# A change to a kernel

A Trainium2 kernel in raw Bass. Each change is traced through the code before it is run; then its result is given, and at the end why.

## The inputs

From the reference program:

~~~python
D_MODEL = 1024
BATCH = 1
SEQ = 256
DEPTH = 2
DEC_BATCH = 1
DEC_SEQ = 32
PAST_LEN = 128
CHUNK = 64
Q_BLOCK = 128
HEAD_DIM = 64
ROPE_THETA = 10000.0
N_HEADS_A = 4
N_KV_A = 2
WINDOW_A = 128
N_HEADS_B = 4
N_IDX_HEADS = 4
IDX_DIM = 64
TOPK_MAX = 256
N_HEADS_C = 4
N_HEADS_D = 4
Q_LORA = 256
KV_LORA = 128
NOPE_DIM = 64
ROPE_DIM = 32
V_DIM_D = 64
D_MIX = (N_HEADS_A + N_HEADS_B + N_HEADS_C) * HEAD_DIM + N_HEADS_D * V_DIM_D
D_FF = 2816
DN_ALPHA = (2 * DEPTH) ** 0.25
DN_BETA = (8 * DEPTH) ** -0.25
LN_EPS = 1e-5
RMS_EPS = 1e-6
IN_SPLITS = (
    N_HEADS_A * HEAD_DIM, N_KV_A * HEAD_DIM, N_KV_A * HEAD_DIM,
    N_HEADS_B * HEAD_DIM, HEAD_DIM, HEAD_DIM,
    N_IDX_HEADS * IDX_DIM, IDX_DIM, N_IDX_HEADS,
    N_HEADS_C * HEAD_DIM, N_HEADS_C * HEAD_DIM, N_HEADS_C * HEAD_DIM,
    Q_LORA, KV_LORA, ROPE_DIM,
)
D_IN = sum(IN_SPLITS)
kernel_name = 'hybrid_streaming_encoder_step'
_drawn_inputs = setup_inputs
def setup_inputs(seed: int = 0) -> dict:
    key = jax.random.key(seed)
    ks = jax.random.split(key, 24)
    def nrm(k, shape, scale):
        return jax.random.normal(k, shape, jnp.float32) * scale
    win = min(WINDOW_A, PAST_LEN)
    return {
        'x_prompt': nrm(ks[0], (BATCH, SEQ, D_MODEL), 1.0),
        'x_sample': nrm(ks[1], (DEC_BATCH, DEC_SEQ, D_MODEL), 1.0),
        'cache_a_k': nrm(ks[2], (DEPTH, DEC_BATCH, win, N_KV_A, HEAD_DIM), 1.0),
        'cache_a_v': nrm(ks[3], (DEPTH, DEC_BATCH, win, N_KV_A, HEAD_DIM), 1.0),
        'cache_b_k': nrm(ks[4], (DEPTH, DEC_BATCH, PAST_LEN, HEAD_DIM), 1.0),
        'cache_b_v': nrm(ks[5], (DEPTH, DEC_BATCH, PAST_LEN, HEAD_DIM), 1.0),
        'cache_b_kidx': nrm(ks[6], (DEPTH, DEC_BATCH, PAST_LEN, IDX_DIM), 1.0),
        'cache_c_k': nrm(ks[7], (DEPTH, DEC_BATCH, PAST_LEN, N_HEADS_C, HEAD_DIM), 1.0),
        'cache_c_v': nrm(ks[8], (DEPTH, DEC_BATCH, PAST_LEN, N_HEADS_C, HEAD_DIM), 1.0),
        'cache_d_ckv': nrm(ks[9], (DEPTH, DEC_BATCH, PAST_LEN, KV_LORA), 1.0),
        'cache_d_krope': nrm(ks[10], (DEPTH, DEC_BATCH, PAST_LEN, ROPE_DIM), 1.0),
        'ln_g': 1.0 + nrm(ks[11], (DEPTH, 3, D_MODEL), 0.02),
        'ln_b': nrm(ks[12], (DEPTH, 3, D_MODEL), 0.02),
        'ffn_gate': nrm(ks[13], (DEPTH, 2, D_MODEL, D_FF), D_MODEL ** -0.5),
        'ffn_up': nrm(ks[14], (DEPTH, 2, D_MODEL, D_FF), D_MODEL ** -0.5),
        'ffn_down': nrm(ks[15], (DEPTH, 2, D_FF, D_MODEL), DN_BETA * D_FF ** -0.5),
        'w_in': nrm(ks[16], (DEPTH, D_MODEL, D_IN), D_MODEL ** -0.5),
        'attn_sinks': nrm(ks[17], (DEPTH, N_HEADS_A), 0.5),
        'g_cq': 1.0 + nrm(ks[18], (DEPTH, Q_LORA), 0.02),
        'g_ckv': 1.0 + nrm(ks[19], (DEPTH, KV_LORA), 0.02),
        'w_uq': nrm(ks[20], (DEPTH, Q_LORA, N_HEADS_D * (NOPE_DIM + ROPE_DIM)), Q_LORA ** -0.5),
        'w_ukv': nrm(ks[21], (DEPTH, KV_LORA, N_HEADS_D * (NOPE_DIM + V_DIM_D)), KV_LORA ** -0.5),
        'w_o': nrm(ks[22], (DEPTH, D_MIX, D_MODEL), DN_BETA * D_MIX ** -0.5),
    }
def setup_inputs(seed=0):
    import zlib
    import numpy as np
    out = dict(_drawn_inputs(seed))
    spreads = {}
    factors = {'cache_c_k': 4.801,
     'cache_d_krope': 3.36,
     'attn_sinks': 54.134,
     'g_cq': 8.0,
     'g_ckv': 2.867}
    for name, (base, spread) in spreads.items():
        noise = np.random.default_rng([zlib.crc32(name.encode()), seed]).standard_normal(out[name].shape)
        drawn = base * np.exp(spread * noise) if base else spread * noise
        out[name] = __import__('jax').numpy.asarray(drawn.astype(out[name].dtype))
    for name, factor in factors.items():
        out[name] = (out[name] * factor).astype(out[name].dtype)
    return out
~~~

## The kernel

This version passes the check below. Parts that the changes do not touch are left out, as marked.

~~~python
from contextlib import ExitStack
import concourse.bass as bass
from concourse import mybir
ALU = mybir.AluOpType
ACT = mybir.ActivationFunctionType
F32 = mybir.dt.float32
F32R = mybir.dt.float32r
BF16 = mybir.dt.bfloat16
AX_X = mybir.AxisListType.X
P = 128
DEPTH = 2
D_MODEL, D_FF = 1024, 2816
SEQ, DEC, PAST = 256, 32, 128
TOK = SEQ + DEC
KEYS = TOK + PAST
SKEYS = PAST + DEC
KD = D_MODEL // P
KF = D_FF // P
HD = 64
Q_LORA, KV_LORA, ROPE_D = 256, 128, 32
# ... lines 21 to 23 left out
DN_ALPHA = (2 * DEPTH) ** 0.25
LN_EPS, RMS_EPS = 1e-5, 1e-6
HIDE = -1e30
TAKEN = -3e38
CH = 2048
GU_CHUNKS = KF
DOWN_SPLIT = (8, 8, 6)
DOWN_CHUNKS = 4 * len(DOWN_SPLIT)
FFN_CHUNKS = GU_CHUNKS + DOWN_CHUNKS
TM_CHUNKS, FM_CHUNKS = 2, 9
MIX_CHUNKS = TM_CHUNKS + FM_CHUNKS + 1
WO_CHUNKS = 4
FFN0_AT, MIX_AT = 0, FFN_CHUNKS
WO_AT = MIX_AT + MIX_CHUNKS
FFN1_AT = WO_AT + WO_CHUNKS
LAYER_CHUNKS = FFN1_AT + FFN_CHUNKS
TM_AT = MIX_AT + 2
POOL_LOW = tuple(range(WO_AT, FFN1_AT))
NRAW, NSPLIT = 3, 3
TURN, ALONE = 6, 4
TURNS = (GU_CHUNKS - ALONE) // TURN
# ... lines 45 to 51 stand in the diff
    return MIX_AT + i + (TM_CHUNKS if i >= 2 else 0)
def fm_chunk(local):
    return local - MIX_AT - (TM_CHUNKS if local >= TM_AT else 0)
def chunk_width(local):
    for at in (FFN0_AT, FFN1_AT):
        if at + GU_CHUNKS <= local < at + FFN_CHUNKS:
            return DOWN_SPLIT[(local - at - GU_CHUNKS) % 3] * 256
    if TM_AT <= local < TM_AT + TM_CHUNKS:
        return 4 * V_TOK
    if MIX_AT <= local < WO_AT - 1:
        return 8 * P * len(FM_TILES[fm_chunk(local)])
    if local == WO_AT - 1:
        return 2 * 3 * P + 512
    return CH
QI, QB, QA, QC = 0, 2, 4, 6
KI, KB, KA, CKV, KC, KR = 0, 1, 2, 3, 4, 6
FM_TILES = ((0, 1), (2, 3), (4, 5), (6, 7), (8, 9), (10, 11), (12,), (13,), (14,))
TILES, PAIRS = 15, 6
T_QI, T_KK, T_KA, T_KC, T_QC, T_QA, T_CQ, T_CKV, T_QB = 0, 2, 3, 4, 6, 8, 10, 12, 13
ROPES = ((T_QI, QI), (T_KK, None), (T_QA, QA), (T_QB, QB))
ROPED = 5
# ... lines 73 to 84 left out
def encoder_program(nc, weights, x_in, ln_gb, rms_g, sinks, k_cache, v_cache, tables, mats, masks, kr_tables,
                    out_y, out_k, out_ka, out_v, out_vs, out_va):
    ctx = ExitStack()
    with ctx:
# ... lines 89 to 102 left out
        hT, _ = sb("hT", [P, KD, TOK])
# ... lines 104 to 114 left out
        gb, _ = sb("gb", [P, DEPTH, 3, 2, KD])
        rg, _ = sb("rg", [P, DEPTH, 3])
        snk, _ = sb("snk", [P, DEPTH, 9])
# ... lines 118 to 124 left out
        rstd, _ = sb("rstd", [P, TOK])
# ... lines 126 to 135 left out
        minus_mean, e = sb("minus_mean", [P, TOK], offset=e)
# ... lines 137 to 166 left out
        ps = ctx.enter_context(nc.psum_tensor("ps", [P, 8, 512], F32))
# ... lines 168 to 179 left out
        def sem(name):
            return ctx.enter_context(nc.semaphore(name))
# ... lines 182 to 188 left out
        zeros_ready = sem("zeros_ready")
        first_high, first_low = sem("first_high"), sem("first_low")
        second_high, second_low = sem("second_high"), sem("second_low")
        high_ready = sem("high_ready")
        low_ready = sem("low_ready")
        chunk_used = sem("chunk_used")
        x_high_ready, x_low_ready = sem("x_high_ready"), sem("x_low_ready")
        h_ready = sem("h_ready")
        silu_ready, gated_ready = sem("silu_ready"), sem("gated_ready")
        hid_high_ready, hid_low_ready = sem("hid_high_ready"), sem("hid_low_ready")
        tile6_ready = sem("tile6_ready")
        z_ready = sem("z_ready")
        zsq_ready = sem("zsq_ready")
        zsq_added = sem("zsq_added")
        zsum_ready, zsqsum_ready = sem("zsum_ready"), sem("zsqsum_ready")
        all_squares_ready = sem("all_squares_ready")
        mean_ready, stat_ready = sem("mean_ready"), sem("stat_ready")
        zx_high_ready, zx_low_ready = sem("zx_high_ready"), sem("zx_low_ready")
        mean_copied = sem("mean_copied")
        columns_ready, half_low_ready = sem("columns_ready"), sem("half_low_ready")
        early_read, early_scaled = sem("early_read"), sem("early_scaled")
# ... lines 210 to 216 stand in the diff
        swapped, swap_read = sem("swapped"), sem("swap_read")
        rows_turned = [sem(f"rows_turned{parity}") for parity in range(2)]
        roped = sem("roped")
        squares_merged = sem("squares_merged")
        latent_squared, latent_summed = sem("latent_squared"), sem("latent_summed")
        latent_rstd_ready, latent_ready = sem("latent_rstd_ready"), sem("latent_ready")
        latent_high_ready, latent_low_ready = sem("latent_high_ready"), sem("latent_low_ready")
        d_projected = sem("d_projected")
        d_copied = sem("d_copied")
        logits_ready, relu_ready, scored = sem("logits_ready"), sem("relu_ready"), sem("scored")
        topk_done = sem("topk_done")
        scores_ready, max_ready, sink_ready = sem("scores_ready"), sem("max_ready"), sem("sink_ready")
        exp1_ready, exp_ready, probs_ready = sem("exp1_ready"), sem("exp_ready"), sem("probs_ready")
        transposed = sem("transposed")
        t_copied_act, t_copied_dve = sem("t_copied_act"), sem("t_copied_dve")
        c_scores_ready, c_log_ready = sem("c_scores_ready"), sem("c_log_ready")
        softplus_ready = sem("softplus_ready")
        c_high_ready, c_low_ready = sem("c_high_ready"), sem("c_low_ready")
        kr_roped, kr_projected, kr_copied, k_shared = sem("kr_roped"), sem("kr_projected"), sem("kr_copied"), sem("k_shared")
        c_sum_ready, c_weights_ready = sem("c_sum_ready"), sem("c_weights_ready")
        weighted_ready = sem("weighted_ready")
        o_high_ready, o_low_ready = sem("o_high_ready"), sem("o_low_ready")
        part_ready, part_added = sem("part_ready"), sem("part_added")
        wo_ready = sem("wo_ready")
        act_link, dve_link, pe_link, pool_link = sem("act_link"), sem("dve_link"), sem("pe_link"), sem("pool_link")
        def ge(eng, semaphore, value):
            if value > 0:
                eng.wait_ge(semaphore, value)
        def first_part(chunk0, pair):
            return chunk0[:, 4 * P * pair:4 * P * pair + 4 * P]
        def gate_bank(t):
            return 2 if t == 3 else (0, 6, 4)[t % 3]
        def down_bank(q):
            return (6, 4)[q % 2]
        def turned(r):
            return cq_x[:, :, :] if r == 1 else relu_l[:, 0:2 * TOK].rearrange("p (j t) -> p j t", j=2)
# ... lines 253 to 259 stand in the diff
            return sum(sums_whole(m) for m in range(n))
        def squares_added(n, q):
            return 2 * n + q
        def stat_banks(n):
            return ps[:, 2, 0:TOK], ps[:, 3, 0:TOK]
        def next_chunks(n):
            return (n // 3 + (n % 3 == 2)) * LAYER_CHUNKS + (MIX_AT, FFN1_AT, FFN0_AT)[n % 3]
        def early_before(n):
            return EARLY.index(n)
        def by_pool(c):
            return c % LAYER_CHUNKS in POOL_LOW and c > 1
        def landed(c):
            return 16 * (c // NRAW + (c % NRAW > 0))
        def hidden(tensor, t, m):
            if isinstance(m, int):
                return tensor[:, t, :]
            return tensor[:, bass.ds(TURN * m + t, 1), :].rearrange("p o n -> p (o n)")
        def c_parts(h):
            return c_z[:, h, 0:256], c_z[:, h, 288:416], c_z[:, h, 256:288], c_z[0:32, h, 416:448]
        def o_halves(name):
            k = 2 * WO_ROW[name]
            return (oc_high[:, :, :], oc_low[:, :, :]) if name == "C" else (x_high[:, k:k + 2, :], x_low[:, k:k + 2, :])
# ... lines 282 to 286 left out
        def _(sp):
            def load(l, local, m):
# ... lines 289 to 292 left out
                if c >= NRAW:
                    sp.wait_ge(low_ready, TURN * m + (c - NRAW + 1))
                if local in (TM_AT + NRAW, TM_AT + NRAW + 1):
                    sp.wait_ge(v_parts_ready, l + 1)
                sp.dma_start(raw[:, local % NRAW, 0:n], src).then_inc(raw_landed[c % NRAW], 16)
            def turn_rows(l, r):
                sp.wait_ge(proj_copied, TILES * l + ROPES[r][0] + 2)
                if r == 2:
                    sp.wait_ge(scored, 3 * l + 1)
                if r == 3:
                    sp.wait_ge(roped, ROPED * l + 3)
                for b in range(4):
                    other = b + 1 - 2 * (b % 2)
                    sp.dma_start(turned(r)[32 * b:32 * b + 32], rope_x[32 * other:32 * other + 32, r % 2, :, :])\
                        .then_inc(rows_turned[r % 2], 16)
            for pair in range(4):
                sp.dma_start(first_part(raw[:, 0, :], pair), first_part(weights[0, 0], pair)).then_inc(first_landed[pair], 16)
                sp.dma_start(hT[:, 2 * pair:2 * pair + 2, :], x_in[:, 2 * pair:2 * pair + 2, :]).then_inc(x_landed[pair], 16)
            for pair in range(4):
                sp.dma_start(first_part(raw[:, 1, :], pair), first_part(weights[0, 1], pair))\
                    .then_inc(second_landed[pair] if pair < 3 else raw_landed[1], 16)
            for l in range(DEPTH):
                local = 2 * int(l == 0)
                while local < LAYER_CHUNKS:
                    if local in (FFN0_AT + ALONE, FFN1_AT + ALONE):
                        with sp.Fori(0, TURNS) as m:
                            for u in range(TURN):
                                load(l, local + u, m)
                        local += TURNS * TURN
                    else:
                        if local == TM_AT + NRAW:
                            turn_rows(l, 0)
                            turn_rows(l, 1)
                        if local == WO_AT:
                            turn_rows(l, 2)
                        if local == WO_AT + 3:
                            turn_rows(l, 3)
# ... lines 330 to 336 stand in the diff
        def _(pool):
            pool.wait_ge(raw_landed[1], 16)
            for dst, src in ((tab, tables), (mat, mats), (gb, ln_gb), (rg, rms_g), (snk, sinks), (kr_tab, kr_tables)):
                pool.dma_start(dst[:], src).then_inc(const_landed, 16)
            pool.dma_start(msk[:, 0:1024], masks[:, 0:1024]).then_inc(const_landed, 16)
            pool.dma_start(rep_bf[:, :], masks[0:32, 1024:1152]).then_inc(const_landed, 16)
            links = [0]
            def link(ins):
                links[0] += 1
                ins.then_inc(pool_link, 1)
                pool.wait_ge(pool_link, links[0])
            def square_sums(n):
                for q in (1, 2):
                    pool.wait_ge(zsq_ready, 5 * n + q + 1)
                    pool.tensor_tensor(zsqsum[:, :, :], zsqsum[:, :, :], zsq[:, :, :], ALU.add).then_inc(zsq_added, 1)
                    pool.wait_ge(zsq_added, squares_added(n, q))
                link(pool.tensor_tensor(zsqsum[:, 0, :], zsqsum[:, 0, :], zsqsum[:, 1, :], ALU.add))
                pool.wait_ge(zsq_ready, 5 * n + 4)
                pool.tensor_tensor(zsqsum[:, 0, :], zsqsum[:, 0, :], zsq[:, 0, :], ALU.add).then_inc(zsqsum_ready, 1)
            def low(l, local):
                c = l * LAYER_CHUNKS + local
# ... lines 358 to 360 left out
                for i in range(4):
                    n = slice(512 * i, 512 * i + 512)
                    ins = pool.tensor_tensor(wl[:, n], r[:, n], wh[:, n].bitcast(F32), ALU.subtract)
                ins.then_inc(low_ready, 1)
            for l in range(DEPTH):
# ... lines 366 to 391 left out
        def _(pe):
# ... lines 393 to 397 left out
            def three(out, wh, wl, xh, xl, first, last):
                pe.matmul(out, wh, xh, start=first, stop=False, skip_group_check=True)
                pe.matmul(out, wh, xl, start=False, stop=False, skip_group_check=True)
                return pe.matmul(out, wl, xh, start=False, stop=last, skip_group_check=True)
# ... lines 402 to 477 left out
            def stats(n):
                if n == 0:
                    pe.wait_ge(const_landed, 8 * 16)
                first = (0 if n not in EARLY else EARLY_MIX if n % 3 == 1 else EARLY_FFN)
                for k in range(first):
                    early_tile(n, k)
                mean, square = stat_banks(n)
                pe.wait_ge(zsum_ready, n + 1)
                if sums_whole(n):
                    pe.matmul(mean, ones, zsum[:, 0, :], start=True, stop=True).then_inc(mean_ready, 1)
                    pe.wait_ge(all_squares_ready, whole_before(n) + 1)
                    pe.matmul(square, ones, zsqsum[:, 0, :], start=True, stop=True).then_inc(stat_ready, 1)
                    for k in range(first, KD):
# ... lines 491 to 497 left out
                pe.matmul(mean, ones, z[:, 7, :], start=False, stop=True, skip_group_check=True).then_inc(mean_ready, 1)
# ... lines 499 to 503 left out
                if n in EARLY:
                    for k in range(first, KD):
                        early_tile(n, k)
            def center_last():
                for j in range(BY_DVE, KD):
                    out = ps[:, last_bank(j), 0:TOK]
                    pe.matmul(out, ident, z[:, j, :], start=True, stop=False, skip_group_check=True)
                    if j == BY_DVE:
                        pe.wait_ge(mean_copied, len(EARLY) + 1)
                    pe.matmul(out, ident, minus_mean[:, :], start=False, stop=True, skip_group_check=True)\
                        .then_inc(last_centered, 1)
# ... lines 515 to 564 left out
            def masked(parts):
                for out, m in parts:
                    first = [P, 2] + list(m.shape[1:])
                    m = m.rearrange("p (o k) -> p o k", o=1) if len(m.shape) == 2 else \
                        m.rearrange("p (o c) k -> p o c k", o=1)
                    yield out, m.to_broadcast(first)
# ... lines 571 to 594 left out
            def scores_d():
# ... lines 596 to 621 left out
                for pairs, last in ((nope, False), (turned, True)):
                    for lo, hi, keys in ((256, 384, slice(TOK, KEYS)), (384, 416, slice(SEQ, TOK))):
                        for (i, g), (q, k) in zip(slots, pairs):
                            rows = 32 * (2 * g + i)
                            mm = pe.matmul(ps[rows:rows + 32, b0, lo:hi], q[:, SEQ:TOK], k[:, keys],
                                           start=False, stop=last, skip_group_check=True)
                mm.then_inc(scores_ready, 1)
            def bcast(m, n):
                return m.rearrange("p (o k) -> p o k", o=1).to_broadcast([P, n, m.shape[-1]])
# ... lines 631 to 748 left out
            def mixer(l):
# ... lines 750 to 781 left out
                def sample_tokens():
                    pe.wait_ge(h_ready, KD * event)
                    for k in range(KD):
                        w = chunk(TM_AT + k // 4)[0].rearrange("p (k n) -> p k n", k=4)[:, k % 4, :]
                        rows = slice(32 * (k % 4), 32 * (k % 4) + 32)
                        mm = pe.matmul(ps[rows, TM_BANK[2], 0:V_TOK], hT[:, k, SEQ:TOK], w, start=(k < 4), stop=(k >= 4),
# ... lines 788 to 849 left out
                def d_queries(j, bank):
                    for k in range(2):
                        last = three(ps[:, bank, 0:TOK], uqh[:, k, j * P:(j + 1) * P], uql[:, k, j * P:(j + 1) * P],
                                     cq_high[:, k, :], cq_low[:, k, :], k == 0, k == 1)
                    return last
                def d_values(bank):
                    for half in range(2):
# ... lines 857 to 861 left out
                        last = pe.matmul(out, xh, ukl[:, 256:512], start=False, stop=True, skip_group_check=True)
                    return last
# ... lines 864 to 913 left out
            for l in range(DEPTH):
# ... lines 915 to 922 left out
        def _(act):
# ... lines 924 to 929 left out
            def high_until(n):
                while split[0] < min(n, DEPTH * LAYER_CHUNKS):
# ... lines 932 to 939 left out
            def ffn(l, i):
# ... lines 941 to 957 left out
                for t in range(ALONE):
                    if f > 0 and t == 0:
                        act.wait_ge(early_scaled, early_before(3 * l + 2 * i - 1) + 1)
                        act.activation(silu_g[:, 0, :], silu_g[:, 0, :], ACT.Silu, bias=shift[:, 0, 1:2]).then_inc(silu_ready, 1)
# ... lines 962 to 974 left out
            def early_high(n, j):
                if n in EARLY:
                    act.activation(zx_high[:, j, 0:TOK], z[:, j, :], ACT.Copy,
                                   scale=gb[:, n // 3, n % 3, 0, j:j + 1]).then_inc(zx_high_ready, 1)
            def early_columns(n):
                return act.activation(zx_high[:, :, TOK:ZW].rearrange("p k c -> p c k"), gb[:, n // 3, n % 3, :, :], ACT.Copy)
            def square(n, q):
# ... lines 982 to 986 left out
                elif q == 0:
# ... lines 988 to 990 left out
                    if n in EARLY:
# ... lines 992 to 1008 left out
                            high_until(next_chunks(n) + NSPLIT)
                        return
                    act.activation(zsq[:, :, :], z[:, 2 * q:2 * q + 2, :], ACT.Square).then_inc(zsq_ready, 1)
                    early_high(n, 2 * q)
                    early_high(n, 2 * q + 1)
            def norm(n):
                l, which = n // 3, n % 3
                act.wait_ge(mean_ready, n + 1)
                act.activation(msq[:, :], stat_banks(n)[0], ACT.Square, scale=1.0 / D_MODEL).then_inc(msq_ready, 1)
                act.activation(minus_mean[:, :], stat_banks(n)[0], ACT.Copy, scale=-1.0 / D_MODEL).then_inc(mean_copied, 1)
                if n in EARLY:
                    high_until(next_chunks(n) + NSPLIT)
                act.wait_ge(var_ready, n + 1)
                link(act.activation(rstd[:, :], var[:, :], ACT.Ln))
                act.activation(rstd[:, :], rstd[:, :], ACT.Exp, scale=-0.5).then_inc(rstd_ready, 1)
                if n < 3 * DEPTH - 1:
                    for j in range(1, KD):
                        act.wait_ge(norm_ready, KD * n + j + 1)
                        act.activation(x_high[:, j, :], z[:, j, :], ACT.Identity,
                                       bias=gb[:, l, which, 1, j:j + 1]).then_inc(x_high_ready, 1)
                        if which > 0 and j == 4:
                            act.preload_act_table_set("silu_and_others")
# ... lines 1031 to 1036 stand in the diff
                                   bias=gb[:, l, which, 1, j:j + 1]).then_inc(h_ready, 1)
                if n in EARLY and which > 0:
                    high_until(next_chunks(n) + NSPLIT + 2)
            def softmax(l, s, scale):
                b1, b0 = SCORES_AT[s], SCORES_AT[s] + 2
                pr, neg, total = prob[:, s % 2, :], neg_m[:, s % 2, :], sums[:, s % 2, :]
                act.wait_ge(max_ready, 2 * (3 * l + s) + 1)
                for h in range(4):
                    ins = act.activation(pr[:, 512 + 256 * h:768 + 256 * h], ps[:, b1 + h // 2, 256 * (h % 2):256 * (h % 2) + 256],
                                         ACT.Exp, bias=neg[:, h:h + 1], scale=scale, accum_out=total[:, h:h + 1])
                ins.then_inc(exp1_ready, 1)
                act.wait_ge(max_ready, 2 * (3 * l + s + 1))
                for h in range(4):
                    act.activation(pr[:, 128 * h:128 * h + 128], ps[:, b0 + h // 2, 128 * (h % 2):128 * (h % 2) + 128],
                                   ACT.Exp, bias=neg[:, 4 + h:5 + h], scale=scale, accum_out=total[:, 4 + h:5 + h])
                if s == 0:
                    act.wait_ge(sink_ready, l + 1)
                    act.activation(sink_e[:, :], top_s[:, :], ACT.Exp)
                act.activation(pr[:, 1536:1696], ps[:, b0, 256:416], ACT.Exp, bias=neg[:, 8:9], scale=scale,
                               accum_out=total[:, 8:9]).then_inc(exp_ready, 1)
            def copy_t(l, s):
                for g in ((0, 1, 2) if s == 0 else (0, 2)):
# ... lines 1059 to 1066 left out
            def mixer(l):
# ... lines 1068 to 1074 left out
                def copy(dst, t, scale=1.0):
                    finished(t)
                    act.activation(dst, ps[:, tile_bank(t), 0:TOK], ACT.Copy, scale=scale).then_inc(proj_copied, 1)
# ... lines 1078 to 1084 left out
                def latent_rstd(r):
                    act.wait_ge(latent_summed, 2 * l + r + 1)
                    out = (msq, var)[r]
                    link(act.activation(out[:, :], ps[:, r, 0:TOK], ACT.Ln, bias=eps[:, :],
                                        scale=1.0 / (Q_LORA, KV_LORA)[r]))
                    act.activation(out[:, :], out[:, :], ACT.Exp, scale=-0.5).then_inc(latent_rstd_ready, 1)
                z4 = ps[:, 2:6, 0:448]
                act.wait_ge(h_ready, KD * (3 * l + 1))
                act.wait_ge(early_scaled, early_before(3 * l) + 1)
                for j in range(2):
                    act.activation(rope_x[:, 0, j, :], silu_g[:, j, :], ACT.Identity,
                                   bias=shift[:, j, 1:2]).then_inc(proj_copied, 1)
# ... lines 1097 to 1129 left out
                link(act.activation(c_z[:, :, :], c_z[:, :, :], ACT.Exp, scale=-1.0))
                act.activation(c_z[:, :, :], c_z[:, :, :], ACT.Ln, bias=1.0).then_inc(c_log_ready, 1)
# ... lines 1132 to 1191 left out
            for pair in range(4):
# ... lines 1193 to 1196 left out
                for j in (2 * pair, 2 * pair + 1):
                    act.activation(x_high[:, j, :], hT[:, j, :], ACT.Copy).then_inc(x_high_ready, 1)
# ... lines 1199 to 1202 left out
            for l in range(DEPTH):
# ... lines 1204 to 1210 left out
        def _(dve):
# ... lines 1212 to 1217 left out
            def low_until(n):
                while split[0] < min(n, DEPTH * LAYER_CHUNKS):
# ... lines 1220 to 1231 left out
            def low_half(c, half, signal=None):
                if c >= DEPTH * LAYER_CHUNKS:
# ... lines 1234 to 1240 left out
                ins = dve.tensor_tensor(wl, r, wh.bitcast(F32), ALU.subtract)
# ... lines 1242 to 1246 left out
            def ffn(l, i):
# ... lines 1248 to 1252 left out
                def gate(t, m=0):
# ... lines 1254 to 1260 left out
                    dve.scalar_tensor_tensor(out=gated[:, t % 2, :], in0=silu_g[:, t % 2, :], scalar=0.5,
                                             in1=ps[:, gate_bank(t) + 1, 0:TOK], op0=ALU.mult, op1=ALU.mult)\
# ... lines 1263 to 1265 left out
                def early_gate():
# ... lines 1267 to 1270 left out
                    for g, out in ((0, silu_g[:, 0, :]), (1, gated[:, 0, :])):
                        ins = dve.scalar_tensor_tensor(out=out, in0=minus_mean[:, :], scalar=shift[:, g, 0:1],
                                                       in1=ps[:, gate_bank(0) + g, 0:TOK], op0=ALU.mult, op1=ALU.add)
                    ins.then_inc(early_read, 1)
                    dve.wait_ge(early_read, early_before(n) + 1)
                    dve.tensor_tensor(silu_g[:, 0, :], silu_g[:, 0, :], rstd[:, :], ALU.mult).then_inc(early_scaled, 1)
                    dve.tensor_scalar(shift[:, 1, 1:2], shift[:, 1, 1:2], 0.5, None, ALU.mult)
                    link(dve.scalar_tensor_tensor(out=gated[:, 0, :], in0=gated[:, 0, :], scalar=0.5, in1=rstd[:, :],
                                                  op0=ALU.mult, op1=ALU.mult))
                    low_until(base + 2 + NSPLIT)
                    dve.wait_ge(silu_ready, f * KF + 1)
                    dve.scalar_tensor_tensor(out=gated[:, 0, :], in0=gated[:, 0, :], scalar=shift[:, 1, 1:2],
                                             in1=silu_g[:, 0, :], op0=ALU.add, op1=ALU.mult).then_inc(gated_ready, 1)
# ... lines 1284 to 1300 left out
            def residual(n, q, used, after):
                ge(dve, h_ready, KD * n)
# ... lines 1303 to 1308 left out
                for tiles in ((2 * q, 2),) if q < 3 else ((6, 1), (7, 1)):
                    at_, count = tiles
# ... lines 1311 to 1314 left out
                    zt, out = z[:, at_:at_ + count, :], ps[:, bank + at_ % 2:bank + at_ % 2 + count, 0:TOK]
                    if n % 3 == 1:
                        dve.tensor_tensor(zt, zt, out, ALU.add).then_inc(z_ready, 1)
                    else:
                        dve.scalar_tensor_tensor(out=zt, in0=hT[:, at_:at_ + count, :], scalar=DN_ALPHA,
                                                 in1=out, op0=ALU.mult, op1=ALU.add).then_inc(z_ready, 1)
                    if at_ == 6:
                        dve.wait_ge(z_ready, 5 * n + 4)
                        ins = dve.tensor_tensor(zsum[:, 0, :], zsum[:, 0, :], z[:, 6, :], ALU.add)
# ... lines 1324 to 1327 left out
                    if at_ == 7 and sums_whole(n):
                        dve.wait_ge(z_ready, 5 * (n + 1))
                        dve.tensor_tensor(zsum[:, 0, :], zsum[:, 0, :], z[:, 7, :], ALU.add).then_inc(zsum_ready, 1)
                        dve.wait_ge(zsqsum_ready, n + 1)
                        dve.wait_ge(zsq_ready, 5 * (n + 1))
                        dve.tensor_tensor(zsqsum[:, 0, :], zsqsum[:, 0, :], zsq[:, 1, :], ALU.add)\
# ... lines 1334 to 1346 left out
                link(dve.tensor_tensor(zsum[:, :, :], z[:, 0:2, :] if q == 1 else zsum[:, :, :], zq, ALU.add))
                if q == 2:
                    link(dve.tensor_tensor(zsum[:, 0, :], zsum[:, 0, :], zsum[:, 1, :], ALU.add))
                if n % 3 != 1:
                    early_low(n, q)
            def early_columns(n):
                dve.tensor_tensor(zx_low[:, :, TOK:ZW].rearrange("p k c -> p c k"), gb[:, n // 3, n % 3, :, :],
                                  zx_high[:, :, TOK:ZW].rearrange("p k c -> p c k").bitcast(F32), ALU.subtract)
            def early_low(n, q):
                if n not in EARLY:
                    return
                l, which = n // 3, n % 3
                if n == q == 0:
                    dve.wait_ge(const_landed, 8 * 16)
                if q == 0 and which != 1:
                    dve.wait_ge(zx_high_ready, KD * early_before(n) + 1)
                    early_columns(n)
                for j in (2 * q, 2 * q + 1):
                    dve.wait_ge(zx_high_ready, KD * early_before(n) + j + 1)
                    dve.scalar_tensor_tensor(out=zx_low[:, j, 0:TOK], in0=z[:, j, :], scalar=gb[:, l, which, 0, j:j + 1],
                                             in1=zx_high[:, j, 0:TOK].bitcast(F32), op0=ALU.mult,
                                             op1=ALU.subtract).then_inc(zx_low_ready, 1)
            def norm(n):
                l, which = n // 3, n % 3
# ... lines 1371 to 1402 stand in the diff
                    low_half(next_chunks(n) + 2, 0, half_low_ready)
# ... lines 1404 to 1415 stand in the diff
                    center(j)
                    if j > 2:
                        low(j - 2)
                    scale(j)
                    if n in EARLY and j == (3 if which == 0 else 4):
# ... lines 1421 to 1426 stand in the diff
                link(ins)
                dve.wait_ge(values_copied, 3 * (l + 1))
                x = v_tok[:, :, V_R:V_TOK].rearrange("p b (h n) -> p b h n", h=2)
                cos, sin = kr_tab[:, 0, :, :], kr_tab[:, 1, :, :]
                for h in range(2):
                    dve.tensor_tensor(kr_a[:, :, h, :], x[:, :, h, :], cos, ALU.mult)
                for h in range(2):
                    ins = dve.tensor_tensor(kr_b[:, :, h, :], x[:, :, 1 - h, :], sin, ALU.mult)
                link(ins)
                dve.tensor_tensor(kr_t[:, :, 0, :], kr_a[:, :, 0, :], kr_b[:, :, 0, :], ALU.subtract)
                dve.tensor_tensor(kr_t[:, :, 1, :], kr_a[:, :, 1, :], kr_b[:, :, 1, :], ALU.add).then_inc(kr_roped, 1)
            def rope_cos(r):
                return qn[:, :, :] if r == 1 else rope_a[:, :, :]
            def rope_first(l, r):
                dve.wait_ge(proj_copied, TILES * l + ROPES[r][0] + 2)
                link(dve.tensor_tensor(rope_cos(r), rope_x[:, r % 2, :, :],
                                       tab[:, 0, 1:2, :].to_broadcast([P, 2, TOK]), ALU.mult))
            def rope_rest(l, r):
                dve.wait_ge(rows_turned[r % 2], turned_count(l, r))
                link(dve.tensor_tensor(rope_b[:, :, :], turned(r),
                                       tab[:, 1, 1:2, :].to_broadcast([P, 2, TOK]), ALU.mult))
# ... lines 1448 to 1450 left out
                if tile is None:
                    cos = rope_cos(r)
                    dve.tensor_tensor(kT[0:64, KI, 0:TOK], cos[0:64, 0, :], rope_b[0:64, 0, :], ALU.add)
                    dve.tensor_tensor(kT[64:128, KB, 0:TOK], cos[64:128, 0, :], rope_b[64:128, 0, :], ALU.add)
                    ins = dve.tensor_tensor(kT[:, KA, 0:TOK], cos[:, 1, :], rope_b[:, 1, :], ALU.add)
                else:
                    if r >= 2:
                        for g in range(2):
                            rows = slice(64 * g, 64 * g + 64)
                            dve.tensor_tensor(qs[rows, r - 2, 64 * g:64 * g + 64].rearrange("p (i t) -> p i t", i=2),
                                              rope_a[rows, :, SEQ:TOK], rope_b[rows, :, SEQ:TOK], ALU.add)
                    ins = dve.tensor_tensor(qT[:, tile:tile + 2, :], rope_a[:, :, :], rope_b[:, :, :], ALU.add)
                ins.then_inc(roped, 1)
                dve.wait_ge(roped, ROPED * l + r + 1)
            def rope_d(l):
                dve.wait_ge(d_copied, 4 * l + 2)
                link(dve.tensor_tensor(rope_a[:, 0, :], rope_x[:, 0, 0, :], tab[:, 0, 0, :], ALU.mult))
                dve.wait_ge(swapped, l + 1)
                dve.tensor_tensor(rope_b[:, 0, :], ps[:, D_SWAP, 0:TOK], tab[:, 1, 0, :], ALU.mult).then_inc(swap_read, 1)
                dve.wait_ge(swap_read, l + 1)
                dve.tensor_tensor(qd_rot[:, :], rope_a[:, 0, :], rope_b[:, 0, :], ALU.add).then_inc(roped, 1)
            s_blk1, s_rest = score[:, 0:256], score[:, 256:416]
            s_blk0, s_smp = s_rest[64:128, 0:128], s_rest[0:32, :]
            def weigh(l, out, mask, relu, h, b, rows):
                w = v_tok[rows, b, W_I + h:W_I + h + 1]
                if h == 0 and mask is None:
                    link(dve.tensor_scalar(out, relu, w, None, ALU.mult))
                else:
                    link(dve.scalar_tensor_tensor(out=out, in0=relu, scalar=w, in1=mask if h == 0 else out,
                                                  op0=ALU.mult, op1=ALU.add))
# ... lines 1481 to 1500 left out
            def choose(first, last):
                for s in top_rounds[first:last]:
# ... lines 1503 to 1505 left out
                if last == len(top_rounds):
                    for rows, a, s in ((slice(0, P), slice(128, 384), s_blk1), (slice(64, P), slice(0, 128), s_blk0),
                                       (slice(0, 32), slice(384, 544), s_smp)):
                        link(dve.tensor_scalar(hide_b[rows, a], s, TAKEN, HIDE, ALU.not_equal, ALU.mult))
                    dve.sem_inc(topk_done, 1)
            def largest(l, s, scale):
                b1, b0 = SCORES_AT[s], SCORES_AT[s] + 2
                sk, neg = snk[:, l, :], neg_m[:, s % 2, :]
                def bound(cols):
                    if s == 0:
                        link(dve.scalar_tensor_tensor(out=top_s[:, cols], in0=top_s[:, cols], scalar=scale, in1=sk[:, cols],
                                                      op0=ALU.mult, op1=ALU.max))
                        return dve.tensor_scalar(neg[:, cols], top_s[:, cols], -1.0, None, ALU.mult)
                    return dve.tensor_scalar(neg[:, cols], top_s[:, cols], -scale, None, ALU.mult)
# ... lines 1520 to 1526 left out
                if s == 0:
                    dve.wait_ge(max_ready, 2 * (3 * l + s + 1))
                    dve.tensor_tensor(top_s[:, :], sk, neg, ALU.add).then_inc(sink_ready, 1)
            def divide(l, s):
                dve.wait_ge(exp_ready, 3 * l + s + 1)
                if s == 0:
                    link(dve.tensor_tensor(sums[:, 0, :], sums[:, 0, :], sink_e[:, :], ALU.add))
                link(dve.reciprocal(recip[:, :], sums[:, s % 2, :]))
                pr = prob[:, s % 2, :]
                for a, n in ((0, 128), (512, 256)):
                    v = pr[:, a:a + 4 * n].rearrange("p (h k) -> p h k", h=4)
                    r = recip[:, 4 * (a == 0):4 * (a == 0) + 4].rearrange("p (h o) -> p h o", o=1).to_broadcast([P, 4, n])
                    dve.tensor_tensor(v, v, r, ALU.mult)
                dve.tensor_scalar(pr[:, 1536:1696], pr[:, 1536:1696], recip[:, 8:9], None, ALU.mult).then_inc(probs_ready, 1)
# ... lines 1541 to 1557 left out
            def early_queries(l):
# ... lines 1559 to 1561 left out
                for j in range(2):
                    ins = dve.scalar_tensor_tensor(out=silu_g[:, j, :], in0=minus_mean[:, :], scalar=shift[:, j, 0:1],
                                                   in1=ps[:, gate_bank(0) + j, 0:TOK], op0=ALU.mult, op1=ALU.add)
                ins.then_inc(early_read, 1)
                dve.wait_ge(early_read, early_before(n) + 1)
                dve.tensor_tensor(silu_g[:, :, :], silu_g[:, :, :],
                                  rstd[:, :].rearrange("p (o t) -> p o t", o=1).to_broadcast([P, 2, TOK]),
                                  ALU.mult).then_inc(early_scaled, 1)
            def mixer(l):
# ... lines 1571 to 1596 left out
                for half in range(2):
                    heads = slice(2 * half, 2 * half + 2)
                    dve.scalar_tensor_tensor(out=c_z[:, heads, :], in0=ps[:, 2 + 2 * half:4 + 2 * half, 0:448], scalar=0.0,
                                             in1=c_z[:, heads, :], op0=ALU.max, op1=ALU.add).then_inc(softplus_ready, 1)
# ... lines 1601 to 1607 left out
                dve.tensor_tensor(cq_sq[:, 0, :], cq_sq[:, 0, :], cq_sq[:, 1, :], ALU.add).then_inc(squares_merged, 1)
# ... lines 1609 to 1619 left out
                for j in range(2):
                    ins = dve.scalar_tensor_tensor(out=cq_x[:, j, :], in0=cq_x[:, j, :], scalar=rg[:, l, j:j + 1],
                                                   in1=msq[:, :], op0=ALU.mult, op1=ALU.mult)
# ... lines 1623 to 1633 left out
                dve.scalar_tensor_tensor(out=kT[:, CKV, 0:TOK], in0=kT[:, CKV, 0:TOK], scalar=rg[:, l, 2:3],
                                         in1=var[:, :], op0=ALU.mult, op1=ALU.mult).then_inc(latent_ready, 1)
# ... lines 1636 to 1668 left out
            def part(l, q):
# ... lines 1670 to 1675 left out
                dve.scalar_tensor_tensor(out=z[:, 2 * q:2 * q + 2, :], in0=hT[:, 2 * q:2 * q + 2, :], scalar=DN_ALPHA,
                                         in1=ps[:, bank:bank + 2, 0:TOK], op0=ALU.mult, op1=ALU.add)\
# ... lines 1678 to 1682 left out
            for j in range(KD):
# ... lines 1684 to 1693 left out
                dve.tensor_tensor(x_low[:, j, :], hT[:, j, :], x_high[:, j, :].bitcast(F32),
# ... lines 1695 to 1703 left out
            for l in range(DEPTH):
# ... lines 1705 to 1710 left out
def _pack_weights(ins, np):
    w = np.zeros((DEPTH, LAYER_CHUNKS, P, CH), np.float32)
# ... lines 1713 to 1726 left out
    for l in range(DEPTH):
# ... lines 1728 to 1755 left out
def _constants(np, bf16):
# ... lines 1757 to 1761 left out
    for which, half in ((0, 16), (1, 32)):
# ... lines 1763 to 1766 left out
        tab[:, 0, which] = np.cos(ang)
        tab[:, 1, which] = sign * np.sin(ang)
        mats[p, which, np.where(p % (2 * half) < half, p + half, p - half)] = 1.0
# ... lines 1770 to 1791 left out
def kernel(**inputs):
# ... lines 1793 to 1800 left out
    gb = np.stack([ins["ln_g"], ins["ln_b"]], 2).reshape(DEPTH, 3, 2, KD, P).transpose(4, 0, 1, 2, 3)
    rg = np.concatenate([ins["g_cq"], ins["g_ckv"]], 1).reshape(DEPTH, 3, P).transpose(2, 0, 1)
    sink = ins["attn_sinks"]
    sinks = np.concatenate([np.broadcast_to(sink, (P, DEPTH, 4)), np.broadcast_to(sink, (P, DEPTH, 4)),
                            np.repeat(sink, 32, axis=1).T[:, :, None]], 2)
    bk, bi, kr = (ins[n][:, 0].transpose(0, 2, 1) for n in ("cache_b_k", "cache_b_kidx", "cache_d_krope"))
    ka = ins["cache_a_k"][:, 0].reshape(DEPTH, PAST, 128).transpose(0, 2, 1)
    kc = ins["cache_c_k"][:, 0].reshape(DEPTH, PAST, 256).transpose(0, 2, 1)
    k_cache = np.stack([np.tile(bi, (1, 2, 1)), np.tile(bk, (1, 2, 1)), ka, ins["cache_d_ckv"][:, 0].transpose(0, 2, 1),
                        kc[:, 0:128], kc[:, 128:256], np.tile(kr, (1, 4, 1))], 2)
    v_cache = np.concatenate([ins["cache_a_v"][:, 0].reshape(DEPTH, PAST, 128), ins["cache_b_v"][:, 0],
                              ins["cache_c_v"][:, 0].reshape(DEPTH, PAST, 256)], 2)
    arrays = {"weights": _pack_weights(ins, np), "x_in": x, "ln_gb": gb, "rms_g": rg, "sinks": sinks,
              "k_cache": k_cache, "v_cache": v_cache, "tables": tab, "mats": mats, "masks": masks, "kr_tables": kr_tab}
    arrays = {k: np.ascontiguousarray(v) for k, v in arrays.items()}
    outs = {"out_y": (P, KD, TOK), "out_k": (DEPTH, P, 7, TOK), "out_ka": (DEPTH, P, 96),
            "out_v": (DEPTH, P, 2, 448), "out_vs": (DEPTH, 32, 448), "out_va": (DEPTH, 96, 128)}
# ... lines 1818 to 1822 left out
    y = r["out_y"].transpose(1, 0, 2).reshape(D_MODEL, TOK).T
    k = r["out_k"].transpose(0, 3, 2, 1)
    v = np.concatenate([r["out_v"].transpose(0, 2, 1, 3).reshape(DEPTH, SEQ, 448), r["out_vs"]], 1)
    ka_s = np.concatenate([r["out_ka"].transpose(0, 2, 1), k[:, SEQ:, KA]], 1)
    va_s = np.concatenate([r["out_va"], v[:, SEQ:, 0:128]], 1)
    def states(s, a_k, a_v):
        n = s.stop - s.start
        kc_ = k[:, s, KC:KC + 2].reshape(DEPTH, 1, n, 4, 64)
        return (a_k.reshape(DEPTH, 1, 128, 2, 64), a_v.reshape(DEPTH, 1, 128, 2, 64), k[:, None, s, KB, 64:128],
                v[:, None, s, V_B:V_B + 64], k[:, None, s, KI, 0:64], kc_,
                v[:, None, s, V_C:V_C + 256].reshape(DEPTH, 1, n, 4, 64), k[:, None, s, CKV], k[:, None, s, KR, 64:96])
# ... lines 1834 to 1836 left out
~~~

## The check

Each version is built for the chip and then run in the instruction-level simulator with its race detector on. The run must end, and the outputs must be finite and agree with the reference within bounds. A version can fail by a data race, a semaphore race, a deadlock, NaN or inf, wrong values, a read of memory that it has not written, or a refusal by the build. The simulator fills memory that was never written with NaN and refuses most reads of bytes that still belong to an earlier tile.

## Change 1, to the kernel above

~~~diff
--- before.py
+++ after.py
@@ -45,7 +45,7 @@
 assert TURNS * TURN + ALONE == GU_CHUNKS and TURN % NRAW == 0 and TURN % NSPLIT == 0
 EARLY = (0, 1, 2, 3, 4)
 EARLY_FFN, EARLY_MIX = 2, 2
-BY_DVE = 3
+BY_DVE = 4
 ZW = SEQ + DEC + 2
 assert LAYER_CHUNKS % NRAW == 0 and LAYER_CHUNKS % NSPLIT == 0
 def fm_local(i):
@@ -210,7 +210,7 @@
         msq_ready, var_ready = sem("msq_ready"), sem("var_ready")
         rstd_ready = sem("rstd_ready")
         centered, norm_ready = sem("centered"), sem("norm_ready")
-        last_centered = sem("last_centered")
+        last_centered, last_row_ready = sem("last_centered"), sem("last_row_ready")
         values_copied = sem("values_copied")
         v_parts_ready, v_parts_copied, v_added = sem("v_parts_ready"), sem("v_parts_copied"), sem("v_added")
         half_ready, proj_copied = sem("half_ready"), sem("proj_copied")
@@ -253,7 +253,7 @@
         def turned_count(l, r):
             return 4 * 16 * (2 * l + r // 2 + 1)
         def last_bank(j):
-            return (0, 1, 6, 7, 4)[j - BY_DVE]
+            return (0, 1, 6, 7)[j - BY_DVE]
         def sums_whole(n):
             return n in EARLY and n % 3 != 1
         def whole_before(n):
@@ -330,7 +330,9 @@
                         load(l, local, 0)
                         local += 1
             for pair in range(4):
-                sp.wait_ge(h_ready, KD * (3 * DEPTH - 1) + 2 * pair + 2)
+                sp.wait_ge(h_ready, KD * (3 * DEPTH - 1) + min(2 * pair + 2, KD - 1))
+                if pair == 3:
+                    sp.wait_ge(last_row_ready, 1)
                 sp.dma_start(out_y[:, 2 * pair:2 * pair + 2, :], hT[:, 2 * pair:2 * pair + 2, :]).then_inc(y_stored, 16)
             sp.wait_ge(y_stored, 4 * 16)
         @block.gpsimd
@@ -1031,6 +1033,12 @@
                         if j == (3 if which == 0 else 6):
                             high_until(next_chunks(n) + NSPLIT + 1)
                     high_until(next_chunks(n) + NSPLIT + (n in EARLY))
+                if n == 3 * DEPTH - 1:
+                    for j in range(KD - 1):
+                        act.wait_ge(norm_ready, KD * n + j + 1)
+                        act.activation(hT[:, j, :], z[:, j, :], ACT.Identity, bias=gb[:, l, which, 1, j:j + 1],
+                                       scale=gb[:, l, which, 0, j:j + 1]).then_inc(h_ready, 1)
+                    return
                 for j in range(KD):
                     act.wait_ge(norm_ready, KD * n + j + 1)
                     act.activation(hT[:, j, :], z[:, j, :], ACT.Identity,
@@ -1371,32 +1379,31 @@
                 def center(j):
                     dve.tensor_tensor(z[:, j, :], minus_mean[:, :], z[:, j, :], ALU.add).then_inc(centered, 1)
                 def scale(j):
-                    if n in EARLY or j < BY_DVE:
-                        dve.wait_ge(centered, KD * n + j + 1)
-                        x = z[:, j, :]
-                    else:
-                        dve.wait_ge(last_centered, j - BY_DVE + 1)
-                        x = ps[:, last_bank(j), 0:TOK]
-                    dve.scalar_tensor_tensor(out=z[:, j, :], in0=x, scalar=gb[:, l, which, 0, j:j + 1],
+                    dve.wait_ge(centered, KD * n + j + 1)
+                    dve.scalar_tensor_tensor(out=z[:, j, :], in0=z[:, j, :], scalar=gb[:, l, which, 0, j:j + 1],
                                              in1=rstd[:, :], op0=ALU.mult, op1=ALU.mult).then_inc(norm_ready, 1)
                 def high_first():
-                    if n == 3 * DEPTH - 1:
-                        return
                     dve.wait_ge(norm_ready, KD * n + 1)
                     dve.tensor_scalar(x_high[:, 0, :], z[:, 0, :], gb[:, l, which, 1, 0:1], None, ALU.add)                       .then_inc(x_high_ready, 1)
                 def low(j):
-                    if n == 3 * DEPTH - 1:
-                        return
                     dve.wait_ge(x_high_ready, KD * (n + 1) + j + 1)
                     dve.scalar_tensor_tensor(out=x_low[:, j, :], in0=z[:, j, :], scalar=gb[:, l, which, 1, j:j + 1],
                                              in1=x_high[:, j, :].bitcast(F32), op0=ALU.add,
                                              op1=ALU.subtract).then_inc(x_low_ready, 1)
+                last = n == 3 * DEPTH - 1
+                if last:
+                    dve.wait_ge(mean_ready, n + 1)
+                    dve.scalar_tensor_tensor(out=z[:, 0, :], in0=stat_banks(n)[0], scalar=-1.0 / D_MODEL, in1=z[:, 0, :],
+                                             op0=ALU.mult, op1=ALU.add).then_inc(centered, 1)
                 dve.wait_ge(msq_ready, n + 1)
                 dve.wait_ge(stat_ready, n + 1)
                 link(dve.scalar_tensor_tensor(out=var[:, :], in0=stat_banks(n)[1], scalar=1.0 / D_MODEL, in1=msq[:, :],
                                               op0=ALU.mult, op1=ALU.subtract))
                 dve.tensor_scalar(var[:, :], var[:, :], 0.0, LN_EPS, ALU.max, ALU.add).then_inc(var_ready, 1)
                 dve.wait_ge(mean_copied, n + 1)
+                if last:
+                    last_rows(n)
+                    return
                 center(0)
                 center(1)
                 if n in EARLY:
@@ -1404,12 +1411,6 @@
                 dve.wait_ge(rstd_ready, n + 1)
                 scale(0)
                 high_first()
-                if n not in EARLY:
-                    for j in range(2, BY_DVE):
-                        center(j)
-                    for j in range(1, KD):
-                        scale(j)
-                    return
                 low(0)
                 scale(1)
                 for j in range(2, KD):
@@ -1421,6 +1422,25 @@
                         low_half(next_chunks(n) + 2, 1)
                 low(KD - 2)
                 low(KD - 1)
+            def last_rows(n):
+                def over_rows(m, count):
+                    return m[:, :].rearrange("p (o t) -> p o t", o=1).to_broadcast([P, count, TOK])
+                dve.tensor_tensor(z[:, 1:BY_DVE, :], over_rows(minus_mean, BY_DVE - 1), z[:, 1:BY_DVE, :],
+                                  ALU.add).then_inc(centered, 1)
+                dve.wait_ge(rstd_ready, n + 1)
+                for first, count in ((0, 1), (1, 2), (3, 1), (4, 2), (6, 2)):
+                    if first < BY_DVE:
+                        dve.wait_ge(centered, KD * n + 1 + (first > 0))
+                        x = z[:, first:first + count, :]
+                    else:
+                        dve.wait_ge(last_centered, first - BY_DVE + count)
+                        x = ps[:, last_bank(first):last_bank(first) + count, 0:TOK]
+                    dve.tensor_tensor(z[:, first:first + count, :], x, over_rows(rstd, count), ALU.mult)\
+                       .then_inc(norm_ready, count)
+                dve.wait_ge(norm_ready, KD * (n + 1))
+                l, which = n // 3, n % 3
+                dve.tensor_scalar(hT[:, KD - 1, :], z[:, KD - 1, :], gb[:, l, which, 0, KD - 1:KD],
+                                  gb[:, l, which, 1, KD - 1:KD], ALU.mult, ALU.add).then_inc(last_row_ready, 1)
             def key_rotation(l):
                 for rows in (slice(32, 64), slice(64, 128)):
                     ins = dve.memset(v_tok[rows, 2, V_R:V_TOK], 0.0)
~~~

### Trace

1. The diff in order.
   - `BY_DVE` goes from 3 to 4.
   - A semaphore `last_row_ready` is added.
   - `last_bank` becomes (0, 1, 6, 7).
   - SP's output waits are capped at `KD - 1`, plus `last_row_ready` for pair 3.
   - ACT's last norm writes seven hT rows with scale and bias, then returns.
   - DVE's `scale`, `high_first` and `low` lose their last-norm branches.
   - For n=5, DVE centres z row 0 straight from `stat_banks(n)[0]` (PSUM bank 2) after `mean_ready`.
   - The old last-norm loop goes, and `last_rows` does rows 1..7.

2. Bank indices and the PE loop. `center_last` runs j=4..7, so `last_bank` gives 0, 1, 6, 7 and index 3 is the last. PE waits `mean_copied >= len(EARLY)+1` = 6, which ACT reaches in the sixth norm. It increments `last_centered` to 1, 2, 3, 4. DVE at first=4, count=2 waits for 4-4+2 = 2 and reads banks 0:2. At first=6 it waits for 4 and reads banks 6:8. PE writing 6 and 7 while DVE reads 0 and 1 touches other banks. The slices are [P,2,288] on both sides. This closes.

3. `centered` counts. Five early norms leave 40. The row 0 instruction makes 41 and the three-row instruction makes 42. The waits in `last_rows` are 40+1+0 = 41 for first=0, and 42 for first=1 and first=3. All increments come from DVE. Row 3 lies inside `z[:, 1:4, :]`, which the instruction counted by 42 wrote. Closed.

4. `norm_ready` counts. The base is 40, with additions 1, 2, 1, 2, 2 giving 41, 43, 44, 46, 48. ACT waits 41..47 for rows 0..6:
   - row 1 waits 42 and passes at 43, when rows 1 and 2 are both written;
   - row 3 waits 44;
   - row 4 waits 45 and passes at 46;
   - row 6 waits 47 and passes at 48.
   
   DVE waits 48 before reading row 7. Could an increment of 2 from a compute instruction be refused? The Trainium skill's overview puts compute increments at 1, but nothing printed shows the builder rejecting 2. This remains a small risk.

5. Arithmetic. Old: z = centred * g * rstd, then + b. New: z = centred * rstd, then ACT computes g*z + b for rows 0..6, and DVE computes the same on row 7 with `ALU.mult, ALU.add`. Both per-partition operands come from gb in F32. `early_high` already passes such a `scale`. Each row gets g exactly once. Row 0 uses bank 2 times -1/D_MODEL plus z, which equals `minus_mean + z`. Closed on value.

6. The output path. `h_ready` is 40 before the last norm, then 41..47. SP waits 42, 44, 46 and 47. Pair 3 covers rows 6 and 7: row 6 is proved by 47 and row 7 by `last_row_ready` 1. No wait needs 48, and the printed tail of ACT's norm has no increment lost to the return, because n=5 is not in EARLY. No deadlock here.

7. The removed branches. `last_rows(n)` returns before `low` and `high_first`, so their deleted guards are not missed. In `scale`, only early norms remain, all of which use `centered`. `last_rows` is defined as a sibling of `norm`, before norm is called at run time, so the name resolves. `minus_mean` is read after `mean_copied >= 6`, and `rstd` after `rstd_ready >= 6`. The broadcasts have shape [P, count, 288], matching the other operands. Closed.

8. The early write of z row 0. Formerly `center(0)` followed `msq_ready`, `stat_ready` and `mean_copied`. Now the write follows only `mean_ready >= 6`. Who still reads row 0? ACT's q=0 square does. Pool's printed chain proves that square before `zsqsum_ready`, but whether PE waits for that before the final mean matmul stands in lines left out. PE's `center_last` reads rows 4..7 only. This stays undecided rather than being a finding.

9. The early read of PSUM. The new DVE line reads `stat_banks(n)[0]` = `ps[:, 2, 0:TOK]` once `mean_ready >= 6`. What is ACT doing then? Its norm begins `act.wait_ge(mean_ready, n + 1)`, then `act.activation(msq[:, :], stat_banks(n)[0], ACT.Square, ...)`, then the Copy into `minus_mean` from the same bank. ACT and DVE are thus released by one increment, on all 128 partitions of bank 2.

10. Does something order these reads? The DVE waits on `msq_ready` and `mean_copied` come after the new instruction. ACT waits on no DVE semaphore between `mean_ready` and its two reads; `var_ready` comes later. So no edge runs either way. Could two reads be harmless? The Trainium skill's PSUM page says no: ScalarE-read with VectorE-read in one bank and quadrant raises `PSUM_COLLISION`, and colliding reads mostly return wrong data.

11. How this differed before. DVE's first statistic read was bank 3, after `msq_ready`, while ACT's Copy read bank 2; those are separate banks. The only DVE use of the mean was through `minus_mean` in SBUF. The new line creates the same-bank pair. Both engines can reach it idle, since DVE has nothing left before this wait and ACT has finished its squares or is near it. At 288 columns the two read windows can easily overlap.

12. Weighing. The counts, shapes, values and output waits hold. The increment by 2 is a weak doubt and the z row 0 ordering is undecided. The strongest fault is the unordered bank 2 pair at n=5. It hangs on the check treating two reads of one bank as a conflict, which leaves real room for a pass. The forecast is a PSUM bank conflict at the last norm.

Verdict before the run: it fails with a data race (chance of passing: 45 in 100).

### Result

The version failed with a data race.

~~~text
PsumBankConflict: PSUM bank conflict (core 0): Activation READ(ps) and the earlier DVE READ(ps) both use PSUM bank 2, partitions 0-31, and nothing orders them: the earlier instruction is DVE instruction #903 and engine Activation is only synchronized with DVE instructions through #902.
Prior Instruction I-10893 : DVE TensorScalarPtr wait:S[mean_ready]>=6 out=[dt.float32@z_55_set:[[2304, 128], [1, 288]]] in=[dt.float32@ps_set+1024:[[4096, 128], [1, 288]], -0.0009765625, dt.float32@z_55_set:[[2304, 128], [1, 288]]] op0=AluOpType.mult reverse0=False op1=AluOpType.add reverse1=False apply_transpose=False is_tensor_scalar_addr=False is_scalar_tensor_tensor=True is_tensor_tensor_scan=False negate_second_output=False  update:S[centered]++1
Current Instruction I-8942 : ACT Activation wait:S[mean_ready]>=6 out=[dt.float32@msq_74_set:[[288, 128], [1, 288]]] in=[dt.float32@ps_set+1024:[[4096, 128], [1, 288]], 0, 0.0009765625, 0] func=ActivationFunctionType.Square  update:S[msq_ready]++1
~~~

## Trying a fix

Steps 9 and 10 found it: DVE #903 is the row 0 centring and the Activation read is the `msq` Square, both released by `mean_ready` 6. ACT knows DVE only through #902. ACT must wait for `centered` 41 first, which keeps the early centring.

~~~diff
--- before.py
+++ after.py
@@ -1017,4 +1017,6 @@
                 l, which = n // 3, n % 3
                 act.wait_ge(mean_ready, n + 1)
+                if n == 3 * DEPTH - 1:
+                    act.wait_ge(centered, KD * n + 1)
                 act.activation(msq[:, :], stat_banks(n)[0], ACT.Square, scale=1.0 / D_MODEL).then_inc(msq_ready, 1)
                 act.activation(minus_mean[:, :], stat_banks(n)[0], ACT.Copy, scale=-1.0 / D_MODEL).then_inc(mean_copied, 1)
~~~

The 41st `centered` increment comes from #903 itself, so both ACT reads of bank 2 follow it. #903 waits only on `mean_ready`, so no cycle forms. The 42nd increment follows `mean_copied`, hence ACT's wait, so the count is not racy. The remaining risk is a fault behind this one: the `norm_ready` increments of 2, the two-bank reads in `last_rows`, or the new `hT` row 7 write. Their counts hold, so a pass is likely. Chance of passing: 87 in 100.

The patched version passed the check.

The run confirms the edge: with ACT waiting for `centered` 41 at n = 5, the check passes, though the patched version was not run on a chip. This cures the fault and keeps the early centring of row 0. It gives up starting ACT's Square and Copy on `mean_ready` alone, so `msq_ready` and `mean_copied` now also depend on DVE's read. The printed lines show no second place to mend.

## Why change 1 failed

The deciding rule is on the Trainium skill's PSUM page: two engines must not access one bank and 32-partition quadrant at once, reads against reads included. The page measured ScalarE-read with VectorE-read raising `PSUM_COLLISION`, mostly with wrong data. Before the change, DVE took the mean from `minus_mean` in SBUF, behind `mean_copied`. A chip would be harmed when the windows overlap (this kernel on a chip: not run).

The trace in hindsight. Steps 9 to 11 decided it. Step 1 is wrong that `last_rows` does only rows 1..7: its loop starts at `(0, 1)`, so it also scales row 0, as steps 3 and 4 count. Recounted: `centered` 41 and 42, `norm_ready` 41, 43, 44, 46, 48, and the output waits 42, 44, 46, 47 all hold.

Step 4's doubt is settled for the check: the patched version still uses `.then_inc(norm_ready, count)` with counts of 2. Step 8 rested on left-out lines; the patched version still writes row 0 after `mean_ready` alone, and the check finds no race there. Step 12's doubt whether the check treats two reads as a conflict is settled: it does.

To carry over. When a change adds an access to PSUM, list every other engine that reads or writes the same bank and 32-partition quadrant, and check that an edge orders each pair, since two reads collide as well.
